# A change to a kernel

A Trainium2 kernel in raw Bass. Each change is traced through the code before it is run; then its result is given, and at the end why.

## The inputs

From the reference program:

~~~python
D_MODEL = 1024
BATCH = 1
SEQ = 256
DEPTH = 1
FOURIER_GROUPS = 4
FOURIER_GROUP_DIM = 128
D_FOURIER = FOURIER_GROUPS * FOURIER_GROUP_DIM
D_CONV = D_MODEL
CONV_WIDTH = 3
N_BRANCHES = 2
D_IN_PROJ = D_FOURIER + 3 * D_CONV + N_BRANCHES * D_MODEL
N_EXPERTS = 16
EC_CAPACITY = 2
D_EXPERT = 2048
N_MOD = 6
RMS_EPS = 1e-6
PLE_DIM = 256
EPS = 1e-6
LRU_WIDTH = 1024
LRU_BLOCKS = 8
LRU_BLOCK = LRU_WIDTH // LRU_BLOCKS
LRU_CONV = 4
LRU_C = 8.0
N_HEADS = 8
HEAD_DIM = 128
N_KV_HEADS = 2
GROUP = N_HEADS // N_KV_HEADS
ATTN_WIDTH = N_HEADS * HEAD_DIM
KV_WIDTH = N_KV_HEADS * HEAD_DIM
IDX_HEADS = 8
IDX_DIM = 64
TOPK_MAX = 256
Q_BLOCK = 128
N_BUCKETS = 32
MAX_DISTANCE = 128
D_FF = 3072
FFN_CONV = 3
IN_SPLITS = (LRU_WIDTH, LRU_WIDTH, ATTN_WIDTH, KV_WIDTH, KV_WIDTH,
             IDX_HEADS * IDX_DIM, IDX_DIM, IDX_HEADS, D_MODEL, D_MODEL)
IN_WIDTH = sum(IN_SPLITS)
DEPTH_3 = 2
N_MIXERS = 3
HEAD_DIM_3 = 64
N_HEADS_3 = D_MODEL // HEAD_DIM_3
D_FF_3 = 2816
def setup_inputs(seed=0):
    out = dict(first_inputs(seed))
    for name, value in second_inputs(seed + 1).items():
        if name != "x":
            out[name + "_2"] = value
    for name, value in third_inputs(seed + 2).items():
        if name != "x":
            out[name + "_3"] = value
    return out
def setup_inputs(seed=0):
    import zlib
    import numpy as np
    out = dict(_drawn_inputs(seed))
    spreads = {}
    factors = {'g_norm_mix': 3.415,
     'b_gate': 7.129,
     'g_norm_moe': 4.852,
     'b_router': 8.0,
     'lru_conv_b_2': 3.728,
     'lru_ba_2': 8.0,
     'lru_bx_2': 8.0,
     'q_norm_2': 7.429,
     'k_norm_2': 7.9,
     'ffn_conv_b_2': 8.0,
     'ple_norm_2': 6.779,
     'ffn1_norm_3': 8.0,
     'mix_norm_3': 8.0,
     'ffn2_norm_3': 8.0,
     'nsa_ck_pe_3': 8.0,
     'swa_sinks_3': 166.33,
     'final_norm_3': 186.408,
     'nsa_cv_pe_3': 8.0}
    for name, (base, spread) in spreads.items():
        noise = np.random.default_rng([zlib.crc32(name.encode()), seed]).standard_normal(out[name].shape)
        drawn = base * np.exp(spread * noise) if base else spread * noise
        out[name] = jnp.asarray(drawn.astype(out[name].dtype))
    for name, factor in factors.items():
        out[name] = (out[name] * factor).astype(out[name].dtype)
    return out
~~~

## The kernel

This version passes the check below. Parts that the changes do not touch are left out, as marked.

~~~python
from contextlib import ExitStack
import numpy as np
import concourse.bass as bass
from concourse import mybir
T, D = 256, 1024
P = 128
TT, DC = T // P, D // P
EPS = 1e-6
NEG = -1e30
NE, CAP, DE = 16, 32, 2048
F2, F3 = 3072, 2816
NSLOT, SLAB = 3, 4096
# ... lines 13 to 58 left out
    at, where, cols = 0, {}, []
# ... lines 60 to 65 left out
def column_inputs(v):
    def col(a):
        a = a.reshape(-1, P)
        return a.T
# ... lines 70 to 80 left out
    at, where, rows = 0, {}, []
# ... lines 82 to 89 left out
        self.split0, self.split_body, self.splits = {}, {}, 0
        self.split_end = []
        self.batch0, self.work0, self.slab0, self.kinds, self.times = {}, {}, {}, {}, {}
# ... lines 93 to 95 left out
    def add(self, name, kinds, frees=(), times=1, split=0):
        self.split0[name], self.split_body[name] = self.splits, split
        self.splits += split * times
        for k in range(times):
            self.split_end += [self.batches + k * len(kinds) + f + 1 for f in frees[:split]]
        self.batch0[name], self.work0[name], self.slab0[name] = self.batches, self.works, self.slabs
        self.kinds[name], self.times[name] = kinds, times
        self.slab0_body[name] = len(frees)
        for k in range(times):
            self.slab_end += [self.batches + k * len(kinds) + f + 1 for f in frees]
        self.batches += times * len(kinds)
        self.works += times * kinds.count("W")
        self.slabs += times * len(frees)
# ... lines 109 to 130 left out
def make_plan():
# ... lines 132 to 140 left out
    for s in range(10):
        p.add(f"in{s}", "WW", [1], split=1)
        p.add(*((f"mod{4 + s // 2}a", "W", [0]) if s % 2 == 0 else (f"mod{4 + s // 2}b", "W")))
    p.add("fourier_out", "WWWW", [3], split=1)
    p.add("mod9a", "W", [0])
    p.add("conv_out", "WWWW", [1, 3], split=2)
    p.add("mod9b", "W")
    p.add("w_o0", "A", [0], split=1)
    p.add("w_o1", "A", [5], split=1)
    p.add("norm1a", "WW")
    p.add("router_bias", "W")
    p.add("norm1b0", "A")
    p.add("w_o1b", "A")
    p.add("norm1b", "WW")
    p.add("router", "WW")
    p.add("probsT", "W")
    p.add("mod10a", "W", [0])
    p.add("mod11a", "W", [0])
    p.add("bias_row", "W")
    p.add("maskT", "W")
    p.add("slots", "W")
    p.add("mod10b", "W")
    p.add("gather0", "WW")
    p.add("mod11b", "W")
    cells = "A" * 7 + "W"
    one = cells + cells + "W" + "WW" + "WW" + cells + "A"
# ... lines 167 to 180 stand in the diff
    p.add("logits2", "W" * 8)
    p.add("lru_out", "WWWW", [1, 3])
    p.add("pv2", "WWW" * 4)
    p.add("attn_out", "WWWW", [1, 3])
    p.add("w_out2", "AA", [0, 1])
    p.add("norm3", "WWWW")
    p.add("ffn2_first", "WWWWA", [1, 3, 4], split=3)
    p.add("ffn2", "WWWWA", [1, 3, 4], times=F2 // 512 - 2, split=3)
    p.add("ffn2_end", "WWWWAAA", [1, 3, 6], split=3)
    p.add("norm4", "WWWW")
    p.add("ple", "WW" * 2 + "WWWW", [1, 3, 7], split=2)
    for n in range(4):
        p.add(f"ffnorm{n}", "WWWW")
        p.add(f"ffn3_{n}_first", "W" * 8 + "A", [3, 7, 8], split=3)
        p.add(f"ffn3_{n}", "W" * 8 + "A", [3, 7, 8], times=3, split=3)
        p.add(f"ffn3_{n}_end", "W" * 12 + "AAA", [3, 7, 11, 12, 14], split=5)
        if n == 0:
            p.add("nsa_norm", "WWWW")
            p.add("nsa_kv0", "WW", [1], split=1)
            p.add("nsa_kv12", "WW" * 2, [1, 3], split=2)
            p.add("nsa_g", "W")
            p.add("nsa_rope_k", "W" * 3)
            p.add("nsa_q", "W" * 7, [1, 6], split=2)
            p.add("cmp_hid0", "W")
            p.add("nsa_rope3", "W")
            p.add("cmp_hid", "W", [0])
# ... lines 207 to 221 left out
def network(nc, dram, out, const_at, col_at, row_at):
# ... lines 223 to 226 left out
    plan = make_plan()
    ctx = ExitStack()
    def sb(name, shape):
        return ctx.enter_context(nc.sbuf_tensor(name, shape, fp32))
    twins = {}
    def twinned(name, shape):
        with nc.sbuf_tensor(name, shape, fp32) as plain:
            pass
        twins[name] = ctx.enter_context(nc.sbuf_tensor(f"{name}_r", shape, fp32r))
        return plain
    def sem(name):
        return ctx.enter_context(nc.semaphore(name))
# ... lines 239 to 241 left out
    ring = [twinned(f"ring{i}", [P, SLAB]) for i in range(NSLOT)]
# ... lines 243 to 246 left out
    xn = twinned("xn", [P, TT, D])
    HT = twinned("HT", [P, 4096])
    hT = HT[:, 2048:4096].rearrange("p (c t) -> p c t", t=T)
    AB, AC = twinned("AB", [P, 4096]), twinned("AC", [P, 4096])
# ... lines 251 to 261 left out
    ones_mean = sb("ones_mean", [P, P])
# ... lines 263 to 272 left out
        at, n = const_at[name]
        v = consts[:, at:at + n]
        return v.rearrange(shape, **k) if shape else v
    def col(name, i=0, n=1):
        return cols[:, col_at[name][0] + i:col_at[name][0] + i + n]
    def row(name):
        at, n = row_at[name]
# ... lines 280 to 286 left out
    fm = lambda a: a[:, :].rearrange("p (c t) -> p c t", t=T)
# ... lines 288 to 320 left out
    h_raw = fm(A[3])
    l_t, l_ua, l_a, l_i, l_tmp, l_g = (fm(A[i]) for i in (0, 1, 2, 3, 4, 8))
    sp8, nsp8, sp_a, sp_b = narrow(8), narrow(8), narrow(8), narrow(8)
    q2 = fm(A[7])
    sq2 = fm(A[6])
    k2 = A[5][:, 0:512].rearrange("p (g t) -> p g t", g=2)
    v2 = A[5][:, 512:1024].rearrange("p (t n) -> p t n", t=TT)
    qi = A[5][:, 1024:2048].rearrange("p (c t) -> p c t", t=T)
    ki = tmp[0][:, 0:T]
    wi = narrow(16).rearrange("p (t h) -> p t h", t=TT)
    sqk = tmp[1]
    bias2 = AB[:, :].rearrange("p (t h s) -> p t h s", t=TT, h=8)
    bias_row = A[3][0:8, 1024:1536]
    msq = [tmp[2], tmp[3]]
# ... lines 335 to 338 left out
    att = [fm(A[4]), fm(A[8])]
    nm2 = narrow(16).rearrange("p (t h) -> p t h", t=TT)
    rs2 = narrow(16).rearrange("p (t h) -> p t h", t=TT)
    pT2 = [tmp[2], tmp[3]]
    o2 = fm(A[1])
# ... lines 344 to 349 stand in the diff
    bc_high, bc_low = fm(twins["A3"]), fm(twins["AC"][:, 0:2048])
    z_high, z_low = h_high, fm(twins["A4"])
    o_high, o_low = h_low, fm(twins["A8"])
    def halves(name, s):
        pieces = split_areas(name, s)
        if len(pieces) == 1:
            at, area = pieces[0]
            n = area.shape[1] // 2
            pieces = [(at, area[:, 0:n]), (at + n, area[:, n:2 * n])]
# ... lines 359 to 364 stand in the diff
            if (plan.split0[name] + s) % 2 == 0:
                return [(0, t_["AB"])]
            return [(0, twins["xn"][:, :, :].rearrange("p t d -> p (t d)")), (2048, t_["A8"])]
        if name in ("nsa_out", "swa_out"):
            a, b = (("A3", "A4"), ("A5", "A6"))[s]
            return [(0, t_[a]), (2048, t_[b])]
        if (name, s) in (("nsa_kv0", 0), ("nsa_kv12", 1), ("nsa_q", 1), ("swa_q", 1)):
            return [(0, t_["AB"])]
        if name in ("nsa_kv12", "nsa_q", "swa_q"):
            return [(0, t_["A6"]), (2048, t_["A8"])]
        if name.startswith("ffn3") and name.endswith("_end") and s >= 3:
            return [(0, twins["AC"])] if s == 3 else [(0, t_["A5"])]
        return ([(0, twins["AB"])], [(0, twins["AC"])], [(0, twins["A3"]), (2048, twins["A4"])])[s]
    xn_flat = xn[:, :, :].rearrange("p t d -> p (t d)")
    w_o_areas = [[AB[:, 0:2048], AB[:, 2048:4096]] if len(split_areas(f"w_o{h}", 0)) == 1 else [xn_flat, A[8][:, :]]
                 for h in range(2)]
    ring_cells = [ring[plan.slab0[name] % NSLOT][:, at:at + 2048]
# ... lines 382 to 430 left out
    slab_loaded = [sem(f"slab_loaded{i}") for i in range(NSLOT)]
# ... lines 432 to 439 left out
    def filled(eng, name, i, it=0):
        eng.wait_ge(products_done, plan.done(name, i) + it * len(plan.kinds[name]))
    def loaded(eng, name, s, it=0):
        n = plan.slab0[name] + s
        per_pass = plan.slab0_body[name] // NSLOT * 32 if plan.times[name] > 1 else 0
        eng.wait_ge(slab_loaded[n % NSLOT], 32 * (n // NSLOT + 1) + it * per_pass)
        return ring[n % NSLOT]
    def split_number(name, s, it=0):
        return plan.split0[name] + s + 1 + it * plan.split_body[name]
    def work_bank(name, i):
        return bank[4 + plan.work(name, i) % 4]
    def copied(eng, name, i, it=0):
        w = plan.work(name, i)
        eng.wait_ge(bank_copied[w % 4], w // 4 + 1 + it * (plan.kinds[name].count("W") // 4))
    def frees(ins, name, i):
        return ins.then_inc(bank_copied[plan.work(name, i) % 4], 1)
# ... lines 456 to 467 left out
    names = ("c_act_ready", "c_pad_ready", "mod_ready", "x_new", "squares_done", "mean_ready", "rstd_ready",
             "xn_ready", "conv_ready", "z_ready", "logit_ready", "exp_ready", "prob_ready", "mask_ready",
             "zeroed", "msq_ready", "sel_ready", "sel_prob_ready", "xe_ready", "w_scaled", "slots_ready", "e_y_ready", "rows_out", "bias_in",
             "lam_exp_in", "lam_exp_out", "sp_ready", "ua_ready", "tanh_done", "decay_done", "mult_in",
             "mult_out", "scan_done", "lru_ready", "rsq_ready", "qk_ready", "relu_used", "att_in", "att_exp",
# ... lines 473 to 479 stand in the diff
    N_INPUTS, N_FILLS = 16 * 9, 5
    R_NORMS = [2, 4, 6, 7, 8, 9, 10, 11]
    def x_parts(k, n):
# ... lines 483 to 501 left out
    def _(sp):
# ... lines 503 to 522 left out
        def load(name, s, halves, it=0, after=None):
# ... lines 524 to 526 left out
            if n >= NSLOT:
                sp.wait_ge(products_done, (plan.slab_end[n - NSLOT] if after is None else after))
            for dst, src in halves:
                sp.dma_start(dst, src).then_inc(slab_loaded[n % NSLOT], 16)
        def slot(name, s):
            return (plan.slab0[name] + s) % NSLOT
        def dense(name, w, n_slabs, c0=0):
            for s in range(n_slabs):
                load(name, s, two_halves(slot(name, s), k_rows(w, c0 + 512 * s, 512), 512))
# ... lines 536 to 577 left out
        dense("w_o1", dram("w_o"), 1, 512)
# ... lines 579 to 599 left out
                expert_cell(i, pair)
        last0 = plan.batch0["experts_last"]
        for i in range(48):
            sp.wait_ge(products_done, cell_used(i, NE // 2 - 1) if i < NCELL
# ... lines 604 to 618 stand in the diff
        dense("attn_out", dram("w_attn_br_2"), 2)
        dense("w_out2", dram("w_out_2"), 2)
        def ffn_slab(name, w_up, w_down, width, f0):
            def slab(s, it):
# ... lines 623 to 634 left out
        dense("ple", w_ple_gate, 2)
# ... lines 636 to 663 left out
        sp.dma_start(out.rearrange("(t p) d -> p t d", p=P), xn[:, :, :]).then_inc(S["out_stored"], 16)
        sp.wait_ge(S["out_stored"], 16)
    @block.tensor
    def _(pe):
        mm = nc.tensor.matmul
        def open_bank(name, i, it=0):
            w = plan.work(name, i)
            if w >= 4:
                pe.wait_ge(bank_copied[w % 4], w // 4 + it * (plan.kinds[name].count("W") // 4))
            return bank[4 + w % 4]
        def slab(name, s, it=0):
            return loaded(pe, name, s, it)
        def split_slab(name, s, it=0):
            number = split_number(name, s, it)
            pe.wait_ge(S["low_ready"], 2 * number - 1)
            low = twins[f"ring{(plan.slab0[name] + s) % NSLOT}"]
            areas, second, whole = split_areas(name, s), halves(name, s)[1][0], []
            def at(c, n):
                if c >= second and not whole:
                    whole.append(pe.wait_ge(S["low_ready"], 2 * number))
                start, area = [a for a in areas if a[0] <= c][-1]
                return area[:, c - start:c - start + n], low[:, c:c + n]
            return at
        def mm3(out_, lhs, rhs, start, stop):
            mm(out_, lhs[0], rhs[0], start=start, stop=False, skip_group_check=True)
            mm(out_, lhs[0], rhs[1], start=False, stop=False, skip_group_check=True)
            return mm(out_, lhs[1], rhs[0], start=False, stop=stop, skip_group_check=True)
        def h_parts(k, at=0, n=T):
            return h_high[:, k, at:at + n], h_low[:, k, at:at + n]
        def batch(ins):
            ins.then_inc(products_done, 1)
        def all_copied(name, idx):
            for i in idx:
                copied(pe, name, i)
# ... lines 698 to 719 left out
        def fresh(k):
            def parts(c, at=0, n=T):
                if c % 2:
                    copied(pe, NORMS[k], c // 2)
                else:
                    pe.wait_ge(S["low_norm"], 4 * split_norm(k) + c // 2 + 1)
                return h_parts(c, at, n)
            return parts
        def rstd_row(k):
            pe.wait_ge(S["r_diag"], R_NORMS.index(k) + 1)
            mm(bank[0][:, 0:T], ones[:, :], diag[:, :, :].rearrange("p t j -> p (t j)"), start=True, stop=True)\
                .then_inc(S["r_summed"], 1)
        def feature_major(name, b0, s, src, n_k, n_f=4, stride=512, c0=0, ready=None, behind=None,
                          batches=None):
            w = slab(name, s)
            for g in range(n_f // 2):
                b = open_bank(name, batches[g] if batches else b0 + g)
                for f in range(2):
                    for k in range(n_k):
                        if ready and g + f == 0:
                            ready(k)
                        at = k * stride + c0 + (2 * g + f) * P
                        last = mm(b[:, f * T:(f + 1) * T], w[:, at:at + P], src[:, k, :],
                                  start=(k == 0), stop=(k == n_k - 1))
                    if behind and f == 0:
                        behind(2 * g)
                batch(last)
                if behind:
                    behind(2 * g + 1)
        def feature_major3(name, b0, s, parts, n_k=DC, n_f=4, stride=512, src=None, between=None):
            w = split_slab(name, s)
            for g in range(n_f // 2):
                if between and g:
                    between()
                b = open_bank(name, b0 + g if between is None or g == 0 else Q_AT[b0 + g])
                for f in range(2):
                    for k in range(n_k):
                        rhs = parts(k) if g + f == 0 or src is None else src(k)
                        last = mm3(b[:, f * T:(f + 1) * T], w(k * stride + (2 * g + f) * P, P), rhs,
                                   k == 0, k == n_k - 1)
                batch(last)
# ... lines 761 to 767 left out
        def to_acc3(name, s, high, low, h=None, ts=range(TT), ready=None):
# ... lines 769 to 876 left out
        pe.wait_ge(S["xT_first"], 2)
# ... lines 878 to 980 left out
        raw_normT(2, "norm2")
        def h_ready(k):
            if k % 2:
# ... lines 984 to 998 stand in the diff
            b = open_bank("lru_ri", i)
            for j in range(2):
                n = 2 * (i % 4) + j
# ... lines 1002 to 1016 stand in the diff
                last = mm(b[64 * d:64 * d + 64, 0:T], w_kiwi[:, k, 0:64], hT[:, k, :], start=(k == 0),
                          stop=(k == DC - 1), tile_position=(0, 64 * d), skip_group_check=True)
        batch(last)
        b = open_bank("kiwi", 1)
        for t in range(TT):
            for k in range(DC):
# ... lines 1023 to 1034 stand in the diff
        all_copied("kiwi", range(1))
        def indexer(i):
            t, m = i // 4, i % 4
            if i >= 2:
                pe.wait_ge(S["relu_done"], i - 1)
            for d in range(2):
                half = slice(64 * d, 64 * d + 64)
                last = mm(bank[2 * (i % 2) + d][:, 0:seen(t)], qi[half, m, t * P:(t + 1) * P], ki[half, 0:seen(t)],
# ... lines 1043 to 1050 left out
        feature_major("gate_b", 0, 0, hT, DC, behind=indexer_pair, batches=GATE_B_AT[0:2])
        feature_major("gate_b", 0, 1, hT, DC, batches=GATE_B_AT[2:4])
        pe.wait_ge(S["qk_ready"], 5)
        for t in range(TT):
            for m in range(4):
                b = open_bank("logits2", 4 * t + m)
                for d in range(2):
                    h = 2 * m + d
                    last = mm(b[:, d * T:d * T + seen(t)], q2[:, h, t * P:(t + 1) * P], k2[:, h // 4, 0:seen(t)],
# ... lines 1060 to 1095 left out
        def gate_up_wide(name, i, w, j, it=0, parts=None):
            for part in range(2):
                b = open_bank(name, 2 * i + part, it)
                both = b[:, :].rearrange("p (a t) -> p a t", a=2)
                for k in range(DC):
                    if parts and part == 0:
                        parts(k)
                    high, low = w(512 * k + 256 * part + P * j, P)
# ... lines 1104 to 1113 left out
        def ffn_first(name, k, tiles, tile):
# ... lines 1115 to 1121 left out
            pe.wait_ge(S["r_row_ready"], R_NORMS.index(k) + 1)
# ... lines 1123 to 1370 left out
    def _(act):
        run = nc.scalar.activation
        def copy_out(name, i, dst, n=512, scale=1.0, rows_=P, it=0):
            filled(act, name, i, it)
            frees(run(dst, work_bank(name, i)[0:rows_, 0:n], ACT.Copy, scale=scale), name, i)
        def squares(k):
            for t in range(TT):
                run(junk[:, t, :], x[:, t, :], ACT.Square, accum_out=ss[:, t:t + 1]).then_inc(S["squares_done"], 1)
# ... lines 1379 to 1384 left out
        def raw_norm(k, name, gain):
            part_squares(k, 0)
            for g in range(4):
                filled(act, name, g)
                for c in range(2):
                    i = 2 * g + c
                    ins = run(h_high[:, i, :], work_bank(name, g)[:, c * T:(c + 1) * T], ACT.Identity,
                              scale=gain[:, i:i + 1])
                ins.then_inc(S["high_norm"], 1)
            part_squares(k, 1)
        def copy_rstd_row(k):
            n = R_NORMS.index(k)
            act.wait_ge(S["r_summed"], n + 1)
            run(r_row[:, :], bank[0][:, 0:T], ACT.Copy).then_inc(S["r_row_ready"], 1)
        def high(name, s, it=0):
            j = split_number(name, s) - 1
            if plan.times[name] == 1 and j >= 2 and not name.startswith("ffn"):
                act.wait_ge(products_done, plan.split_end[j - 2])
            w = loaded(act, name, s, it)
            for at, area in halves(name, s):
                run(area[:, :], w[:, at:at + area.shape[1]], ACT.Copy).then_inc(S["high_ready"], 1)
        def two(name, i, fn):
# ... lines 1407 to 1412 left out
        run(c_act, col("c", 0, 8), ACT.Silu).then_inc(S["c_act_ready"], 1)
# ... lines 1414 to 1422 left out
        for g in range(4):
            filled(act, "norm0", g)
            for c in range(2):
                k = 2 * g + c
                for dst in (hT[:, k, :], h_high[:, k, :]):
                    ins = run(dst, bank[g][:, c * T:(c + 1) * T], ACT.Identity,
                              scale=g_mix[:, k:k + 1], bias=modc[:, k:k + 1])
            ins.then_inc(S["h0_copied"], 1)
# ... lines 1431 to 1435 left out
        for i in range(2):
            filled(act, "dft_b", i)
            run(y_high[:, 2 * i:2 * i + 2, :].rearrange("p g t -> p (g t)"), work_bank("dft_b", i)[:, :],
                ACT.Copy).then_inc(S["y_high"], 1)
# ... lines 1440 to 1466 left out
        for t in range(TT):
# ... lines 1468 to 1470 left out
            if t == 0:
                filled(act, "norm1b0", 0)
                for g in range(2):
                    run(xT[:, 4 + 2 * g:6 + 2 * g, 0:P],
                        work_bank("norm1b", g)[:, :].rearrange("p (c t) -> p c t", c=2)[:, :, 0:P], ACT.Copy)\
                        .then_inc(S["xT_first"], 1)
# ... lines 1477 to 1480 left out
        copy_out("bias_row", 0, bias_row, rows_=8)
        def expert(name, pos, it, i_hT, i_down):
# ... lines 1483 to 1485 left out
            copy_out(name, at + E_SCAT, scat_now, n=T, it=it)
            for half in range(2):
                copy_out(name, at + i_hT + half, e_hT[:, half * T:(half + 1) * T], n=T, it=it)
# ... lines 1489 to 1495 left out
        for h in range(2):
            for t in range(TT):
                p = TT * h + t
                act.wait_ge(S["x_new"], x_parts(2, p + 1))
                part = slice(512 * h, 512 * h + 512)
                for dst, src, total in ((acc[t][h][:, :], acc[t][h][:, :], ss4),
                                        (junk[:, t, part], x[:, t, part], sg4)):
# ... lines 1503 to 1523 stand in the diff
        for c in range(DC):
            ins = run(l_t[:, c, :], l_a[:, c, :], ACT.Tanh, scale=sp8[:, c:c + 1])
        ins.then_inc(S["tanh_done"], 1)
# ... lines 1527 to 1546 stand in the diff
            frees(run(l_a[:, 2 * i:2 * i + 2, :].rearrange("p g t -> p (g t)"), work_bank("gate_a", i)[:, :],
                      ACT.Sigmoid), "gate_a", i)
        for i in range(8):
            filled(act, *SCORE_AT[i])
            if i >= 2:
                act.wait_ge(S["relu_used"], i - 1)
            else:
                filled(act, "qk_ms", 3)
            n = seen(i // 4)
            run(relu_s[i % 2][:, :, 0:n],
                bank_pair[i % 2][:, :].rearrange("p (d n) -> p d n", d=2)[:, :, 0:n], ACT.Relu, scale=64 ** -0.5)\
                .then_inc(S["relu_done"], 1)
# ... lines 1559 to 1569 left out
        for m in range(4):
            for d in range(2):
                copy_out("pv2", 3 * m + d, pT2[d][:, 0:384], n=384)
# ... lines 1573 to 1610 left out
        for i in range(4):
            filled(act, "ple", i)
            frees(run(p_gate[:, i // 2, i % 2, :], work_bank("ple", i)[:, :], ACT.Sigmoid,
                      scale=rstd[:, i % 2:i % 2 + 1]), "ple", i)
# ... lines 1615 to 1632 left out
        for b in range(2):
# ... lines 1634 to 1637 left out
            for t in range(TT):
                ins = run(v3[:, b, t, :], work_bank("nsa_kv12", 2 * b + 1)[:, t * T:(t + 1) * T], ACT.Identity,
                          scale=rstd[:, t:t + 1])
# ... lines 1641 to 1673 left out
        for m in range(8):
# ... lines 1675 to 1684 left out
            run(o_high[:, m, :], work_bank("nsa_heads", nsa_at(m, "out"))[:, 0:T], ACT.Copy).then_inc(S["o_high"], 1)
# ... lines 1686 to 1696 left out
        for t in range(TT):
            ins = run(v4[:, t, :], work_bank("swa_kv", 0)[:, T + t * P:T + (t + 1) * P], ACT.Identity,
                      scale=rstd[:, t:t + 1])
# ... lines 1700 to 1708 left out
        def swa_high(m):
            filled(act, "swa_heads", swa_at(m, "out"))
            run(o_high[:, m, :], work_bank("swa_heads", swa_at(m, "out"))[:, 0:T], ACT.Copy).then_inc(S["o_high"], 1)
# ... lines 1712 to 1728 left out
    def _(pool):
# ... lines 1730 to 1755 left out
        for dst, src in loads:
# ... lines 1757 to 1759 left out
        pool.dma_start(skew_row.rearrange("(h j) -> h j", h=8), bias_row).then_inc(S["rows_out"], 16)
        rsqrt(2)
        filled(pool, "lru_x", 1)
        pool.wait_ge(S["rows_out"], 16)
# ... lines 1764 to 1769 stand in the diff
        pool.wait_ge(S["x_new"], x_parts(1, 4))
        pool.dma_start(row("gate_m"), wide(dram("final_norm"), 0, P)).then_inc(S["final_row_in"], 16)
        for k in range(4, len(NORMS)):
            rsqrt(k)
    @block.vector
    def _(dve):
        v = nc.vector
        link = Chain(dve, "dve")
        def mean(k):
            dve.wait_ge(S["squares_done"], squares_upto(k))
            if k == 0:
                v.tensor_scalar(ms, ss, 1.0 / D, EPS, ALU.mult, ALU.add).then_inc(S["mean_ready"], 1)
            else:
                v.scalar_tensor_tensor(ms, ss4[:, 0:2], EPS, ss4[:, 2:4], ALU.add, ALU.add)\
                    .then_inc(S["mean_ready"], 1)
            dve.wait_ge(S["rstd_ready"], norm_no(k))
        def normalise(k, rows=False):
            mean(k)
            for t in range(TT):
                dst, src = (xn, x[:, t, :]) if rows else (diag, ident)
                v.tensor_scalar(dst[:, t, :], src, rstd[:, t:t + 1], None, ALU.mult).then_inc(S["xn_ready"], 1)
        def low(name, s, it=0):
            slot = (plan.slab0[name] + s) % NSLOT
            for half, (at, area) in enumerate(halves(name, s)):
                dve.wait_ge(S["high_ready"], 2 * split_number(name, s, it) - 1 + half)
                part = slice(at, at + area.shape[1])
                v.tensor_tensor(twins[f"ring{slot}"][:, part], ring[slot][:, part], area[:, :].bitcast(fp32),
                                      ALU.subtract).then_inc(S["low_ready"], 1)
        def low_norm(k, name, gain):
            for i in range(DC):
# ... lines 1800 to 1806 left out
                else:
                    ins.then_inc(S["low_norm"], 1)
        def rstd_diag(k):
# ... lines 1810 to 1813 left out
            ins.then_inc(S["r_diag"], 1)
        def rstd_row_in(k):
            dve.wait_ge(S["r_row_ready"], R_NORMS.index(k) + 1)
# ... lines 1817 to 1854 left out
        for g in range(4):
            dve.wait_ge(S["h0_copied"], g + 1)
            two = slice(2 * g, 2 * g + 2)
# ... lines 1858 to 1860 left out
        for i in range(2):
            dve.wait_ge(S["y_high"], i + 1)
            two = slice(2 * i, 2 * i + 2)
# ... lines 1864 to 1912 left out
        for i in range(4):
            filled(dve, "fourier_out", i)
            two = slice(2 * i, 2 * i + 2)
            frees(v.tensor_tensor(f_z[:, two, :].rearrange("p c t -> p (c t)"), work_bank("fourier_out", i)[:, :],
                                  f_ga[:, two, :].rearrange("p c t -> p (c t)"), ALU.mult), "fourier_out", i)
        for i in range(4):
# ... lines 1919 to 1921 left out
            two = slice(2 * i, 2 * i + 2)
# ... lines 1923 to 1971 left out
        v.tensor_tensor(logit[:, :, :], logit[:, :, :], wide(rmax[:, :].rearrange("p (t a) -> p t a", a=1), 2, NE),
                        ALU.subtract).then_inc(S["logit_ready"], 1)
# ... lines 1974 to 1981 left out
        src = probT
# ... lines 1983 to 2076 left out
        for k in range(DC):
            filled(dve, "norm2", k // 2)
            ins = v.tensor_scalar(h_raw[:, k, :], work_bank("norm2", k // 2)[:, (k % 2) * T:(k % 2 + 1) * T],
                                  col("mix_norm_2", k), None, ALU.mult)
            if k % 2:
                frees(ins, "norm2", k // 2)
            else:
                ins.then_inc(S["h_even"], 1)
        dve.wait_ge(S["squares_done"], squares_upto(2))
        link(v.scalar_tensor_tensor(ms4[:, 0:2], ss4[:, 0:2], EPS, ss4[:, 2:4], ALU.add, ALU.add))
        link(v.tensor_tensor(ms4[:, 2:4], sg4[:, 0:2], sg4[:, 2:4], ALU.add))
        v.scalar_tensor_tensor(ms4[:, 2:4], ms4[:, 0:2], EPS, ms4[:, 2:4], ALU.mult, ALU.add)\
# ... lines 2089 to 2092 left out
        ins.then_inc(S["r_diag"], 1)
        rstd_row_in(2)
        for i in range(4):
            copied(dve, "norm2", i)
        r_two = wide(r_row.rearrange("p (c t) -> p c t", c=1), 1, 2)
# ... lines 2098 to 2120 stand in the diff
        link(v.tensor_tensor(l_i[:, :, :], l_i[:, :, :], l_ua[:, :, :], ALU.mult))
        dve.wait_ge(S["tanh_done"], 1)
        link(v.tensor_scalar(l_tmp[:, :, :], l_t[:, :, :], 1.0, None, ALU.add))
        link(v.reciprocal(l_tmp[:, :, :], l_tmp[:, :, :]))
        v.tensor_tensor(l_t[:, :, :], l_t[:, :, :], l_tmp[:, :, :], ALU.mult).then_inc(S["mult_in"], 1)
        dve.wait_ge(S["mult_out"], 1)
        link(v.tensor_tensor(l_i[:, :, :], l_i[:, :, :], l_t[:, :, :], ALU.mult))
        dve.wait_ge(S["decay_done"], 1)
        for c in range(DC):
            ins = v.tensor_tensor_scan(out=l_ua[:, c, :], data0=l_a[:, c, :], data1=l_i[:, c, :], initial=0.0,
                                       op0=ALU.mult, op1=ALU.add)
        ins.then_inc(S["scan_done"], 1)
        dve.wait_ge(S["scan_done"], 1)
# ... lines 2134 to 2148 stand in the diff
                dve.wait_ge(S["relu_done"], 4 * t + m + 1)
                r, s_ = relu_s[m % 2], score[:, t, 0:seen(t)]
                for d in range(2):
                    w = wi[:, t, 2 * m + d:2 * m + d + 1]
# ... lines 2153 to 2193 left out
        def gated_lru(i):
            copied(dve, "gate_a", i)
            filled(dve, "lru_out", i)
            two = slice(2 * i, 2 * i + 2)
# ... lines 2198 to 2208 left out
        for i in range(4):
            copied(dve, "gate_b", GATE_B_AT[i])
            filled(dve, "attn_out", i)
            two = slice(2 * i, 2 * i + 2)
# ... lines 2213 to 2219 left out
        def add_parts(k, name, batches, scale):
            dve.wait_ge(S["x_new"], x_parts(k, 0))
            if k == 4:
                dve.wait_ge(S["x_scaled"], TT)
# ... lines 2224 to 2232 left out
        n_f = F2 // P
# ... lines 2234 to 2315 left out
        def rope_tables(k):
            rstd_row_in(k)
            v.tensor_tensor(cos_r[:, :], const("rope_cos"), r_row[:, :], ALU.mult)
            v.tensor_tensor(sin_r[:, :], const("rope_sin"), r_row[:, :], ALU.mult).then_inc(S["rope_table"], 1)
            dve.wait_ge(S["rope_table"], 1 + (k == 10))
        def rope(name, i, a, n):
# ... lines 2322 to 2325 left out
            t_ = tmp[i % 2][:, 0:n * T].rearrange("p (c t) -> p c t", c=n)
# ... lines 2327 to 2330 left out
            v.tensor_tensor(a, a, t_, ALU.add).then_inc(S["rope_ready"], 1)
# ... lines 2332 to 2373 left out
        for i, (src, pe_) in enumerate(((kp, "nsa_ck_pe_3"), (vp, "nsa_cv_pe_3"))):
# ... lines 2375 to 2407 left out
        v.tensor_tensor(pc[:, :, :, :].rearrange("p t h b -> p (t h) b"), pc[:, :, :, :].rearrange("p t h b -> p (t h) b"),
                        wide(cm[:, :, :].rearrange("p t (h a) -> p (t h) a", a=1), 2, NB),
                        ALU.subtract).then_inc(S["cmp_in"], 1)
# ... lines 2411 to 2466 left out
        def swa_max(m):
            nm, two = nm3[:, 0, m % 2, :, :], slice(2 * m, 2 * m + 2)
# ... lines 2469 to 2528 left out
~~~

## The check

Each version is built for the chip and then run in the instruction-level simulator with its race detector on. The run must end, and the outputs must be finite and agree with the reference within bounds. A version can fail by a data race, a semaphore race, a deadlock, NaN or inf, wrong values, a read of memory that it has not written, or a refusal by the build. The simulator fills memory that was never written with NaN and refuses most reads of bytes that still belong to an earlier tile.

## Change 1, to the kernel above

~~~diff
--- before.py
+++ after.py
@@ -167,14 +167,15 @@
     p.add("experts", one + one, times=NE // 2 - 1)
     p.add("experts_last", one + cells + cells + "W" + "WW" + cells + "AA")
     p.add("norm2", "WWWW")
-    p.add("lru_x", "WWWW", [1, 3])
-    p.add("lru_gate", "WWWW", [1, 3])
-    p.add("q", "WWWW", [1, 3])
+    p.add("lru_x", "WW", [1])
+    p.add("lru_x1", "WW", [1], split=1)
+    p.add("lru_gate", "WWWW", [1, 3], split=2)
+    p.add("q", "WWWW", [1, 3], split=2)
+    p.add("kv", "WW", [1], split=1)
+    p.add("qk_ms", "W" * 5)
+    p.add("qi", "WW", [1], split=1)
     p.add("lru_ri", "W" * 8, [7])
-    p.add("kv", "WW", [1])
-    p.add("qi", "WW", [1])
     p.add("kiwi", "WW")
-    p.add("qk_ms", "W" * 5)
     p.add("gate_a", "WWWW", [1, 3])
     p.add("score", "AA")
     p.add("gate_b", "AAWAAAAWWW", [7, 9])
@@ -344,6 +345,7 @@
     merged = fm(A[0])
     h_both = twins["HT"][:, :].rearrange("p (a c t) -> p a c t", a=2, t=T)
     h_high, h_low = h_both[:, 0, :, :], h_both[:, 1, :, :]
+    h2_high, h2_low = fm(twins["AB"][:, 0:2048]), fm(twins["AB"][:, 2048:4096])
     hid_high = twins["A8"][:, 0:1536].rearrange("p (f t) -> p f t", t=T)
     hid_low = twins["A0"][:, 0:1536].rearrange("p (f t) -> p f t", t=T)
     y_high, y_low = (twins["A0"][:, at:at + 1024].rearrange("p (g t) -> p g t", g=4) for at in (0, 1024))
@@ -359,6 +361,10 @@
         return pieces
     def split_areas(name, s):
         t_ = {n: twins[n][:, :] for n in ("AB", "A3", "A4", "A5", "A6", "A8")}
+        if name in ("lru_x1", "lru_gate", "q", "kv", "qi"):
+            if (plan.split0[name] + s - plan.split0["lru_x1"]) % 2 == 0:
+                return [(0, twins["AC"][:, 2048:4096]), (2048, t_["A4"])]
+            return [(0, t_["A3"]), (2048, twins["xn"][:, :, :].rearrange("p t d -> p (t d)"))]
         if name == "swa_kv":
             return [(0, t_["AB"][:, 0:2048])]
         if name in ("uf", "fourier_out", "conv_out", "w_o0", "w_o1") or name.startswith("in"):
@@ -473,7 +479,7 @@
              "att_ready", "merged_ready", "conv_in", "gelu_done", "rope_ready", "final_row_in", "high_ready",
              "low_ready", "high_norm", "h0_split", "y_high", "o_high", "hid_whole", "hid_split", "cmp_x_ready", "cmp_in",
              "cmp_exp", "cmp_ready", "max3_ready", "exp3_done", "masks16_ready", "p3_ready", "out_ready",
-             "out_stored", "low_norm", "x_scaled", "h_even", "relu_done", "h0_copied", "h_scaled", "xT_first", "r_diag", "r_summed", "r_row_ready", "rope_table")
+             "out_stored", "low_norm", "x_scaled", "h_even", "relu_done", "h0_copied", "h_scaled", "h2_high", "h2_split", "xT_first", "r_diag", "r_summed", "r_row_ready", "rope_table")
     S = {n: sem(n) for n in names}
     NORMS = ["norm0", "norm1", "g_final", "norm2", "norm3", "norm4", "ffnorm0", "nsa_norm", "ffnorm1",
              "ffnorm2", "swa_norm", "ffnorm3", "final"]
@@ -604,15 +610,16 @@
                        else last0 + cell_batch(L_CELLS, i - NCELL))
             expert_cell(i, NE // 2 - 1)
         w_in2 = dram("w_in_2")
-        dense("lru_x", w_in2, 2, 0)
+        dense("lru_x", w_in2, 1, 0)
+        dense("lru_x1", w_in2, 1, 512)
         dense("lru_gate", w_in2, 2, 1024)
         dense("q", w_in2, 2, 2048)
+        dense("kv", w_in2, 1, 3072)
+        dense("qi", w_in2, 1, 3584)
         sl = slot("lru_ri", 0)
         gate_w = [dram(n).rearrange("(b c) d -> c b d", c=P) for n in ("lru_wa_2", "lru_wx_2")]
         load("lru_ri", 0, [(ring[sl][:, i * D:(i + 1) * D].rearrange("p (b d) -> p b d", b=8), gate_w[i])
                            for i in range(2)])
-        dense("kv", w_in2, 1, 3072)
-        dense("qi", w_in2, 1, 3584)
         dense("gate_a", w_in2, 2, 4168)
         dense("gate_b", w_in2, 2, 5192)
         dense("lru_out", dram("w_lru_br_2"), 2)
@@ -984,15 +991,32 @@
                 copied(pe, "norm2", k // 2)
             else:
                 pe.wait_ge(S["h_even"], k // 2 + 1)
-        def h_scaled(k):
+        def h2_parts(k, at=0, n=T):
+            return h2_high[:, k, at:at + n], h2_low[:, k, at:at + n]
+        def h2_fresh(k):
             if k % 2 == 0:
-                pe.wait_ge(S["h_scaled"], k // 2 + 1)
+                pe.wait_ge(S["h2_split"], k // 2 + 1)
+            return h2_parts(k)
         feature_major("lru_x", 0, 0, h_raw, DC, ready=h_ready, behind=lambda f: rstd_row(2) if f == 0 else None)
-        feature_major("lru_x", 2, 1, hT, DC, ready=h_scaled)
+        feature_major3("lru_x1", 0, 0, h2_fresh, src=h2_parts)
         for s in range(2):
-            feature_major("lru_gate", 2 * s, s, hT, DC)
+            feature_major3("lru_gate", 2 * s, s, h2_parts)
         for s in range(2):
-            feature_major("q", 2 * s, s, hT, DC)
+            feature_major3("q", 2 * s, s, h2_parts)
+        feature_major3("kv", 0, 0, h2_parts, n_f=2)
+        w = split_slab("kv", 0)
+        b = open_bank("kv", 1)
+        for t in range(TT):
+            for k in range(DC):
+                last = mm3(b[:, t * T:(t + 1) * T], h2_parts(k, t * P, P), w(512 * k + 256, 256), k == 0, k == DC - 1)
+        batch(last)
+        all_copied("q", range(4))
+        copied(pe, "kv", 0)
+        for i in range(5):
+            b = open_bank("qk_ms", i)
+            src = sq2[:, 2 * i:2 * i + 2, :].rearrange("p c t -> p (c t)") if i < 4 else sqk[:, :]
+            batch(mm(b[:, :], ones_mean[:, :], src, start=True, stop=True))
+        feature_major3("qi", 0, 0, h2_parts)
         pe.wait_ge(S["ua_ready"], 1)
         w = slab("lru_ri", 0)
         for i in range(8):
@@ -1002,15 +1026,6 @@
                 at = (i // 4) * D + n * P
                 last = mm(b[:, j * T:(j + 1) * T], w[:, at:at + P], l_ua[:, n, :], start=True, stop=True)
             batch(last)
-        feature_major("kv", 0, 0, hT, DC, n_f=2)
-        w = ring[plan.slab0["kv"] % NSLOT]
-        b = open_bank("kv", 1)
-        for t in range(TT):
-            for k in range(DC):
-                last = mm(b[:, t * T:(t + 1) * T], hT[:, k, t * P:(t + 1) * P], w[:, 512 * k + 256:512 * k + 512],
-                          start=(k == 0), stop=(k == DC - 1))
-        batch(last)
-        feature_major("qi", 0, 0, hT, DC)
         b = open_bank("kiwi", 0)
         for d in range(2):
             for k in range(DC):
@@ -1023,12 +1038,6 @@
                 last = mm(b[:, t * 8:(t + 1) * 8], hT[:, k, t * P:(t + 1) * P], w_kiwi[:, k, 64:72],
                           start=(k == 0), stop=(k == DC - 1))
         batch(last)
-        all_copied("q", range(4))
-        copied(pe, "kv", 0)
-        for i in range(5):
-            b = open_bank("qk_ms", i)
-            src = sq2[:, 2 * i:2 * i + 2, :].rearrange("p c t -> p (c t)") if i < 4 else sqk[:, :]
-            batch(mm(b[:, :], ones_mean[:, :], src, start=True, stop=True))
         for s in range(2):
             feature_major("gate_a", 2 * s, s, hT, DC)
         all_copied("qi", range(2))
@@ -1503,21 +1512,52 @@
                     run(dst, src, ACT.Square, scale=D ** -0.5,
                         accum_out=total[:, p:p + 1]).then_inc(S["squares_done"], 1)
         copy_rstd_row(2)
-        for i in range(2, 4):
-            copy_out("lru_x", i, l_t[:, 2 * i:2 * i + 2, :].rearrange("p g t -> p (g t)"))
         for i in range(4):
+            two_ = slice(2 * i, 2 * i + 2)
+            act.wait_ge(S["h_scaled"], i + 1)
+            run(h2_high[:, two_, :], hT[:, two_, :], ACT.Copy).then_inc(S["h2_high"], 1)
+        high("lru_x1", 0)
+        filled(act, "lru_x", 1)
+        high("lru_gate", 0)
+        for i in range(2):
+            copy_out("lru_x1", i, l_t[:, 4 + 2 * i:6 + 2 * i, :].rearrange("p g t -> p (g t)"))
+        for i in range(4):
+            if i % 2 == 0:
+                high(*(("lru_gate", 1), ("q", 0))[i // 2])
             copy = l_g[:, 2 * i:2 * i + 2, :].rearrange("p g t -> p (g t)")
             filled(act, "lru_gate", i)
             frees(run(copy, work_bank("lru_gate", i)[:, :], ACT.Gelu_apprx_tanh), "lru_gate", i)
         for i in range(4):
+            if i % 2 == 0:
+                high(*(("q", 1), ("kv", 0))[i // 2])
             filled(act, "q", i)
             run(q2[:, 2 * i:2 * i + 2, :].rearrange("p g t -> p (g t)"), work_bank("q", i)[:, :], ACT.Copy)
             frees(run(sq2[:, 2 * i:2 * i + 2, :].rearrange("p g t -> p (g t)"), work_bank("q", i)[:, :],
                       ACT.Square), "q", i)
-        for i in range(8):
+        high("qi", 0)
+        filled(act, "kv", 0)
+        run(k2[:, :, :].rearrange("p g t -> p (g t)"), work_bank("kv", 0)[:, :], ACT.Copy)
+        frees(run(sqk[:, :], work_bank("kv", 0)[:, :], ACT.Square), "kv", 0)
+        copy_out("kv", 1, v2[:, :, :].rearrange("p t n -> p (t n)"))
+        def rsq(i):
+            act.wait_ge(S["msq_ready"], i + 1)
+            run(msq[i % 2][:, :], msq[i % 2][:, :], ACT.Sqrt).then_inc(S["rsq_ready"], 1)
+        def ri(i):
             dst, bias = ((l_a, "lru_ba_2"), (l_i, "lru_bx_2"))[i // 4]
             two("lru_ri", i, lambda f, b: run(dst[:, 2 * (i % 4) + f, :], b, ACT.Sigmoid,
                                               bias=col(bias, 2 * (i % 4) + f)))
+        for i in range(2):
+            rsq(2 * i)
+            if i == 0:
+                rsq(1)
+            copy_out("qi", i, qi[:, 2 * i:2 * i + 2, :].rearrange("p g t -> p (g t)"))
+        ri(0)
+        rsq(3)
+        for i in range(1, 5):
+            ri(i)
+        rsq(4)
+        for i in range(5, 8):
+            ri(i)
         for i in range(4):
             copied(act, "lru_ri", i)
         act.wait_ge(S["sp_ready"], 1)
@@ -1527,20 +1567,11 @@
         for c in range(DC):
             ins = run(l_a[:, c, :], l_a[:, c, :], ACT.Exp, scale=nsp8[:, c:c + 1])
         ins.then_inc(S["decay_done"], 1)
-        act.wait_ge(S["mult_in"], 1)
-        run(l_t[:, :, :], l_t[:, :, :], ACT.Sqrt, scale=2.0).then_inc(S["mult_out"], 1)
-        filled(act, "kv", 0)
-        run(k2[:, :, :].rearrange("p g t -> p (g t)"), work_bank("kv", 0)[:, :], ACT.Copy)
-        frees(run(sqk[:, :], work_bank("kv", 0)[:, :], ACT.Square), "kv", 0)
-        copy_out("kv", 1, v2[:, :, :].rearrange("p t n -> p (t n)"))
-        for i in range(2):
-            copy_out("qi", i, qi[:, 2 * i:2 * i + 2, :].rearrange("p g t -> p (g t)"))
         filled(act, "kiwi", 0)
         frees(run(ki, work_bank("kiwi", 0)[:, 0:T], ACT.Copy), "kiwi", 0)
         copy_out("kiwi", 1, wi[:, :, :].rearrange("p t h -> p (t h)"), n=16, scale=8 ** -0.5)
-        for i in range(5):
-            act.wait_ge(S["msq_ready"], i + 1)
-            run(msq[i % 2][:, :], msq[i % 2][:, :], ACT.Sqrt).then_inc(S["rsq_ready"], 1)
+        act.wait_ge(S["mult_in"], 1)
+        run(l_t[:, :, :], l_t[:, :, :], ACT.Sqrt, scale=2.0).then_inc(S["mult_out"], 1)
         act.wait_ge(S["scan_done"], 1)
         for i in range(4):
             filled(act, "gate_a", i)
@@ -1764,6 +1795,7 @@
         pool.dma_start(skew.rearrange("(p n) -> p n", p=P), wide(skew_row.rearrange("(p n) -> p n", p=1), 0, P))\
             .then_inc(S["rows_out"], 16)
         pool.wait_ge(S["rows_out"], 32)
+        filled(pool, "qi", 1)
         for t in range(TT):
             src = bass.AP(tensor=skew.tensor, offset=T - 1 - P * t, ap=[[8 * 512 - 1, P], [512, 8], [1, T]])
             pool.dma_start(bias2[:, t, :, :], src).then_inc(S["bias_in"], 16)
@@ -2098,23 +2130,45 @@
         for i in range(4):
             two = slice(2 * i, 2 * i + 2)
             v.tensor_tensor(hT[:, two, :], h_raw[:, two, :], r_two, ALU.mult).then_inc(S["h_scaled"], 1)
+        for i in range(4):
+            two = slice(2 * i, 2 * i + 2)
+            dve.wait_ge(S["h2_high"], i + 1)
+            v.tensor_tensor(h2_low[:, two, :], hT[:, two, :], h2_high[:, two, :].bitcast(fp32), ALU.subtract)\
+                .then_inc(S["h2_split"], 1)
+        low("lru_x1", 0)
         for t in range(TT):
             v.tensor_scalar(x[:, t, :], x[:, t, :], rstd4[:, t:t + 1], None, ALU.mult).then_inc(S["x_scaled"], 1)
         for i in range(2):
             filled(dve, "lru_x", i)
             frees(v.tensor_tensor(l_t[:, 2 * i:2 * i + 2, :], work_bank("lru_x", i)[:, :].rearrange(
                 "p (c t) -> p c t", c=2), r_two, ALU.mult), "lru_x", i)
-        for i in range(4):
+        low("lru_gate", 0)
+        for i in range(2):
             copied(dve, "lru_x", i)
+            copied(dve, "lru_x1", i)
         for c in range(DC):
             ins = v.tensor_scalar(l_ua[:, c, :], l_t[:, c, :], col("lru_conv_w_2", 3 * DC + c),
                                   col("lru_conv_b_2", c), ALU.mult, ALU.add)
         for s in (1, 2, 3):
             link(ins)
+            if s < 3:
+                low(*(("lru_gate", 1), ("q", 0))[s - 1])
             for c in range(DC):
                 ins = v.scalar_tensor_tensor(l_ua[:, c, s:T], l_t[:, c, 0:T - s], col("lru_conv_w_2", (3 - s) * DC + c),
                                              l_ua[:, c, s:T], ALU.mult, ALU.add)
         ins.then_inc(S["ua_ready"], 1)
+        low("q", 1)
+        low("kv", 0)
+        low("qi", 0)
+        for i in range(5):
+            a, r = (q2[:, 2 * i:2 * i + 2, :] if i < 4 else k2[:, :, :]).rearrange("p c t -> p (c t)"), msq[i % 2]
+            filled(dve, "qk_ms", i)
+            frees(v.tensor_scalar(r[:, :], work_bank("qk_ms", i)[:, :], EPS, None, ALU.add), "qk_ms", i)
+            copied(dve, "qk_ms", i)
+            v.reciprocal(r[:, :], r[:, :]).then_inc(S["msq_ready"], 1)
+            dve.wait_ge(S["rsq_ready"], i + 1)
+            v.scalar_tensor_tensor(a, a, col("q_norm_2" if i < 4 else "k_norm_2"), r[:, :], ALU.mult, ALU.mult)\
+                .then_inc(S["qk_ready"], 1)
         dve.wait_ge(S["ua_ready"], 1)
         for i in range(4, 8):
             copied(dve, "lru_ri", i)
@@ -2134,15 +2188,6 @@
         for i in range(4):
             copied(dve, "lru_gate", i)
         v.tensor_tensor(l_ua[:, :, :], l_ua[:, :, :], l_g[:, :, :], ALU.mult).then_inc(S["lru_ready"], 1)
-        for i in range(5):
-            a, r = (q2[:, 2 * i:2 * i + 2, :] if i < 4 else k2[:, :, :]).rearrange("p c t -> p (c t)"), msq[i % 2]
-            filled(dve, "qk_ms", i)
-            frees(v.tensor_scalar(r[:, :], work_bank("qk_ms", i)[:, :], EPS, None, ALU.add), "qk_ms", i)
-            copied(dve, "qk_ms", i)
-            v.reciprocal(r[:, :], r[:, :]).then_inc(S["msq_ready"], 1)
-            dve.wait_ge(S["rsq_ready"], i + 1)
-            v.scalar_tensor_tensor(a, a, col("q_norm_2" if i < 4 else "k_norm_2"), r[:, :], ALU.mult, ALU.mult)\
-                .then_inc(S["qk_ready"], 1)
         copied(dve, "kiwi", 1)
         for t in range(TT):
             for m in range(4):
~~~

### Trace

1. Hunks in order.
- Plan: `lru_x` is cut into `lru_x` and `lru_x1`. The `lru_x1`, `lru_gate`, `q`, `kv` and `qi` entries become split. `kv`, `qk_ms` and `qi` move ahead of `lru_ri`.
- Views: `h2_high`/`h2_low` lie on the two halves of AB.
- `split_areas`: AC[2048:4096] with A4, or A3 with xn.
- Names: semaphores `h2_high` and `h2_split`.
- SP: loads follow the new plan order.
- PE: `feature_major3`, `kv` by `mm3`, `qk_ms` moved.
- ACT: h2 copies, seven `high` calls, `rsq`/`ri` interleaved, kiwi copies before `mult_out`.
- Pool: `filled(pool, "qi", 1)` before the bias2 DMA.
- DVE: h2_low, seven `low` calls, the qk loop moved.

2. Plan order against issue order. Call the first `lru_x` work 0: lru_x 0-1, lru_x1 2-3, gate 4-7, q 8-11, kv 12-13, qk_ms 14-18, qi 19-20, lru_ri 21-28, kiwi 29-30, gate_a from 31. PE issues exactly this order. The old total to gate_a was 4+4+4+8+2+2+2+5 = 31, so later banks keep their numbers. With lru_x as slab 0: x1 is 1, gate 2-3, q 4-5, kv 6, qi 7, lru_ri 8, gate_a 9. SP loads in that order, and the total is unchanged. Each slab still has two DMAs, matching `32 * (n // NSLOT + 1)`.

3. Split numbers, taking x1 as 0: gate 1,2; q 3,4; kv 5; qi 6. ACT calls `high` as x1, gate0, gate1 (gate loop i=0), q0 (i=2), q1 (q loop i=0), kv (i=2), qi. DVE calls `low` as x1, gate0, gate1 (s=1), q0 (s=2), q1, kv, qi. The orders agree, so `2 * number - 1 + half` names the right half. Does the shift by seven disturb later parity? The absolute-parity branch is only for `uf`, `in*`, `fourier_out`, `conv_out` and `w_o*`, all earlier. This closes.

4. Area reuse. Even splits take AC[2048:4096]+A4, odd ones A3+xn. For gate1 `high` waits `split_end[j - 2]`, the end of x1's last batch; q0 waits gate0, q1 gate1, kv q0, qi q1. PE has read an area before ACT rewrites it. Does gate0 overwrite h_raw, which is also A3? PE readers: `filled(act, "lru_x", 1)` stands before `high("lru_gate", 0)`. The DVE readers are the hT multiplies, and ACT has waited `h_scaled` up to 4. Closed.

5. A3 is also l_i and A4 is l_tmp. ACT's `ri(4)` writes l_i after lru_ri batch 4, which PE issues after kv and qi; matmuls complete in program order. l_tmp is written after `tanh_done`, which follows all lru_ri copies, hence after qi. Among the other printed stage buffers, A0, A1, A5, A6, A7 and A8 are disjoint from the split areas. Whether w_kiwi or anything else live sits in AC[2048:4096] is in lines left out.

6. AB. Could bias2 overwrite h2? Pool now waits qi batch 1, PE's last use of h2_parts; kiwi and gate_a read hT. DVE's read of h2_high precedes `h2_split`, which PE waited for. Pool's extra wait feeds only bias2, so no printed wait of qi depends on it. As to the earlier contents of AB, ACT reaches h2_high only after `h_scaled`, which depends on rstd_row in lru_x, hence after PE's expert matmuls. Non-PE readers of AB there are not printed.

7. First readers of h2. ACT waits `h_scaled >= i+1`, copies two chunks, increments `h2_high`; DVE waits `h2_high >= i+1`, subtracts, increments `h2_split`. At k=0 PE wants 1, at k=2 wants 2, at k=6 wants 4. DVE's read of hT after its own write needs a semaphore, since the Trainium skill's VectorE page says the DRAIN does not make same-engine read-after-write safe; the chain h_scaled → ACT → h2_high supplies it. hT for kiwi and gate_a is covered by the same chain though PE's `h_scaled` wait is gone. The high halves PE reads are covered through DVE's wait.

8. Legality. h2_high, h2_low, areas and ring lows are all fp32r twins, so `mm3` has matching operands. ACT and DVE write them through those names. The subtract has two SBUF inputs starting at partition 0, so one quadrant. In `kv` batch 1, c = 512k+256 with width 256: k=3 gives 1792..2048 in the first piece, k=4 gives 2304..2560 in the second. Nothing crosses 2048. The t=0 group finishes before the t=1 group starts in the same bank, so clearing written-bits there costs nothing.

9. Deadlock, first trips. lru_x1 opens banks 2,3 without needing lru_x copies. DVE does `low("lru_x1")`, then the lru_x copies, then `low("lru_gate", 0)`: PE x1 needs only the first. ACT copies x1, then `high` gate1, whose slab 3 needs slab 0 freed by lru_x. DVE's conv waits for both copies, then gives gate1's low at s=1 and q0's at s=2. ACT reaches `high` gate1 before `filled(lru_gate, 0)` and q0 before `filled(lru_gate, 2)`, so neither engine waits on a later call. `high("qi")` needs q1's end, and slab 7 needs slab 4 freed; both precede kv.

10. Middle trip, the qk chain. qk 14 needs q2, 16 needs kv0, 17 needs kv1, all copied by ACT before `rsq(0)`. Work 18 needs qk0 freed. Qi at 19 needs qk1 freed, which follows rsq(0); 20 needs qk2 freed, which follows rsq(1). ACT does rsq 0, 1, then copies qi 0: satisfied. lru_ri 21 needs qk3 freed, after rsq(2), which ACT has done before copying qi 1. Work 22 needs qk4 freed, after rsq(3), and ACT does `ri(0)`, `rsq(3)`, `ri(1)`. Works 23,24 need qi copied. `rsq(4)` comes after `ri(4)`, but none of these needs it. No cycle.

11. Last trips. kiwi 29,30 need lru_ri 4,5 copied; gate_a 33 needs kiwi 0, which ACT copies before `mult_out`. kiwi does not need `mult_in`, so this order is safe. DVE reaches lru after five qk passes, all met. lru_ri's wait on `ua_ready` is met before DVE's q1 low.

12. Shared tmp: sqk is tmp[1], ki tmp[0], msq tmp[2] and tmp[3], mutually disjoint. msq[0] at i=2 follows DVE's `rsq_ready` wait and, through DVE's `copied` wait for qk1, its own read for i=0. PE reads sq2 after `all_copied("q", range(4))`.

13. Added precision is in line with the reference. No fault is found in the printed lines. The riskiest new access is the bias2 DMA over h2 in AB, closed by `filled(pool, "qi", 1)`; the remaining doubt is unseen tenants of AC's upper half, A4 or xn. The forecast is a pass.

Verdict before the run: it passes the check (chance of passing: 80 in 100).

### Result

The version passed the check. It also gave the right result on a Trainium2 chip.

## Why change 1 passed

A near version deadlocked:

~~~text
DeadlockException: Deadlock detected!
simulate(): machine quiescent with 65 timeline(s) still parked — deadlock:
  core 0 I-11198: parked on SemWait { wait: SyncWait { sync_type: semaphore, id: 100, ant_name: Some("products_done"), wait_mode: sem_ge_imm, wait_value: Some(587), wait_reg: None }, receive_overhead_ns: 8 }
  core 0 I-12359: parked on SemWait { wait: SyncWait { sync_type: semaphore, id: 136, ant_name: Some("mean_ready"), wait_mode: sem_ge_imm, wait_value: Some(4), wait_reg: None }, receive_overhead_ns: 35 }
[cut]
~~~

From that version to this one:

~~~diff
--- before.py
+++ after.py
@@ -1552,10 +1552,11 @@
                 rsq(1)
             copy_out("qi", i, qi[:, 2 * i:2 * i + 2, :].rearrange("p g t -> p (g t)"))
-        for i in range(4):
-            ri(i)
+        ri(0)
         rsq(3)
-        for i in range(4, 8):
+        for i in range(1, 5):
             ri(i)
         rsq(4)
+        for i in range(5, 8):
+            ri(i)
         for i in range(4):
             copied(act, "lru_ri", i)
~~~

The pass holds because ACT runs `rsq(3)` right after `ri(0)`. In `open_bank`, each product waits until the one four earlier has left its bank.

Counting from the first `lru_x`, `qk_ms` is 14 to 18 and `lru_ri` is 21 to 28. So `lru_ri` 1, product 22, needs product 18, `qk_ms` 4, to be copied out. DVE copies `qk_ms` 4 only after `dve.wait_ge(S["rsq_ready"], i + 1)` with i=3, which `rsq(3)` meets. That ring comes from the code.

The near version ran `ri(0)` to `ri(3)` before `rsq(3)`. ACT then waited in `ri(1)` for product 22, PE waited for DVE to free 18, and DVE waited for ACT's `rsq(3)`. The wait on `products_done` 587 is likely ACT's in `ri(1)`; the message names no engine. The `mean_ready` 4 wait is likely Pool's in a later `rsqrt`, a follower outside the ring.

`ri(0)` may stay ahead: product 21 needs 17, whose copy follows `rsq(2)`. Moving `rsq(4)` forward is not needed by this count, since 26 to 28 reuse the banks of 22 to 24; that arrangement alone was not run.

The trace in hindsight. The forecast was right. Step 10 decided it: it recounted the banks and found that the order `ri(0)`, `rsq(3)`, `ri(1)` frees product 18 before ACT waits for 22. Step 13 ranked the bias2 DMA as riskiest, although the near version broke at step 10's place.

Step 6 is false in "Pool's extra wait feeds only bias2": the same Pool queue later issues the `final_norm` DMA and `rsqrt(k)` for k from 4, so those wait behind `filled(pool, "qi", 1)` too. They belong to later norms, so no ring follows.

Steps 5 and 6 left the other tenants of AC's upper half and the non-PE readers of AB to left-out lines; the passing run found no race there. Step 13's "Added precision is in line with the reference" was a guess, borne out by the result.

To carry over. When work that ping-pongs between two engines is interleaved with products on a ring of four banks, check for each wait whether the product four earlier can be copied out without an instruction that stands later in the waiting engine's own queue.
